# A change to a kernel

A Trainium2 kernel in raw Bass. Each change is traced through the code before it is run; then its result is given, and at the end why.

## The inputs

From the reference program:

~~~python
D_MODEL = 1024
BATCH = 1
SEQ = 512
DEPTH = 1
DEC_BATCH = 8
DEC_SEQ = 1
PAST_LEN = 4096
PAGE_SIZE = 128
HEAD_SIZE = 64
C_RWKV = D_MODEL // 2
N_RWKV_HEADS = C_RWKV // HEAD_SIZE
D_DECAY_LORA = 64
D_ICLR_LORA = 64
D_GATE_LORA = 128
GN_EPS = 64e-5
C_CONV = D_MODEL // 2
CONV_WIDTH = 31
N_MEM = 256
N_XHEADS = 4
XHEAD_DIM = D_MODEL // N_XHEADS
D_FF = -(-8 * D_MODEL // (3 * 256)) * 256
W_RWKV = 3 * C_RWKV + D_DECAY_LORA + D_ICLR_LORA + D_GATE_LORA
W_IN = W_RWKV + 2 * C_CONV + 2 * D_MODEL
NORM_EPS = 1e-6
LN_EPS = 1e-5
kernel_name = "rwkv7_conformer_gated_hybrid_step"
~~~

The reference program's inputs, by name, type and shape:

~~~text
x_prompt: float32 [1, 512, 1024]
x_sample: float32 [8, 1, 1024]
mem_prompt: float32 [1, 256, 1024]
state_rwkv: float32 [1, 8, 8, 64, 64]
state_shift: float32 [1, 8, 1792]
state_conv: float32 [1, 8, 30, 512]
cache_mem_k: float32 [1, 8, 256, 4, 256]
cache_mem_v: float32 [1, 8, 256, 4, 256]
w_in: float32 [1, 1024, 4864]
tshift_mu: float32 [1, 1792]
decay_w0: float32 [1, 512]
decay_w2: float32 [1, 64, 512]
iclr_a0: float32 [1, 512]
iclr_a2: float32 [1, 64, 512]
gate_g2: float32 [1, 128, 512]
k_k: float32 [1, 512]
k_a: float32 [1, 512]
r_k: float32 [1, 8, 64]
lnx_g: float32 [1, 512]
lnx_b: float32 [1, 512]
w_out_rwkv: float32 [1, 512, 1024]
glu_b: float32 [1, 1024]
conv_w: float32 [1, 31, 512]
conv_b: float32 [1, 512]
conv_ln_g: float32 [1, 512]
conv_ln_b: float32 [1, 512]
w_pw: float32 [1, 512, 1024]
b_pw: float32 [1, 1024]
merge_gate_b: float32 [1, 2048]
w_out: float32 [1, 1024, 1024]
g_mix_pre: float32 [1, 1024]
g_mix_post: float32 [1, 1024]
g_mem: float32 [1, 1024]
w_q: float32 [1, 1024, 1024]
w_k: float32 [1, 1024, 1024]
w_v: float32 [1, 1024, 1024]
w_o_x: float32 [1, 1024, 1024]
g_x_pre: float32 [1, 1024]
g_x_post: float32 [1, 1024]
g_ffn_pre: float32 [1, 1024]
g_ffn_post: float32 [1, 1024]
w_gate_up: float32 [1, 1024, 5632]
w_down: float32 [1, 2816, 1024]
~~~

## The kernel

This version passes the check below. Parts that the changes do not touch are left out, as marked.

~~~python
import concourse.bass as bass
from concourse import mybir
F32 = mybir.dt.float32
F32R = mybir.dt.float32r
ALU = mybir.AluOpType
ACT = mybir.ActivationFunctionType
AX = mybir.AxisListType
P = 128
D = 1024
KT = D // P
T = 512
B = 8
NT = T + B
HALF = NT // 2
C = 512
NP = C // P
HS = 64
NC = T // HS
# ... lines 19 to 38 left out
B_MIX = 54
B_OUT = 70
B_Q = 78
B_O = 86
B_UP = 94
B_DOWN = 138
N_BLOCKS = B_DOWN + 3 * KT
DOWN_KT = (8, 8, 6)
# ... lines 47 to 53 stand in the diff
N_STEPS = len(STEPS)
def emptied(engine, pair, upto):
    per_pair = sum(engine in e for _, _, e in STEPS)
    return pair * per_pair + sum(engine in e for _, _, e in STEPS[:upto])
def hybrid_step_kernel(nc, A, O):
# ... lines 59 to 63 left out
    def buf(name, shape, dt=F32):
        size = 4
        for n in shape[1:]:
            size *= n
        t = nc.alloc_sbuf_tensor_at(name, shape, dt, offset=cursor[0])
        cursor[0] += (size + 31) // 32 * 32
        assert cursor[0] <= nc.sbuf_usable_end, (name, cursor[0])
        return t
    ident = buf("ident", [P, P])
    stack_id = buf("stack_id", [P, HS])
    head_ones = buf("head_ones", [P, P])
    head_mean = buf("head_mean", [P, P])
# ... lines 76 to 83 left out
    w_raw = buf("w_raw", [P, RAW_SLOTS, KT, P])
    w_hi = buf("w_hi", [P, 2, KT, P], F32R)
    w_lo = buf("w_lo", [P, 2, KT, P], F32R)
    h_hi = buf("h_hi", [P, KT, NT], F32R)
    h_lo = buf("h_lo", [P, KT, NT], F32R)
# ... lines 89 to 114 left out
    tmp2 = buf("tmp2", [P, NT])
    kh = buf("kh", [P, NT])
    glu_sig = rs
    glu = buf("glu", [P, TAPS - 1 + NT])
    ar = buf("ar", [P, NC, 2, HS])
# ... lines 120 to 127 stand in the diff
    wg = buf("wg", [P, NC, 2 * HS])
    h_add = buf("h_add", [P, NC, HS])
    s_all = buf("s_all", [P, NC + 1, HS])
    pair_end = cursor[0]
    cursor[0] = shared
    x_tok = buf("x_tok", [P, T // P, D])
    xs_tok = buf("xs_tok", [B, D])
    x_fm = buf("x_fm", [P, KT, NT])
# ... lines 136 to 170 left out
    x_res = buf("x_res", [P, KT, NT])
# ... lines 172 to 205 left out
    ps = nc.alloc_psum_tensor("ps", [P, 8, 512], F32)
    def sem(name):
        return nc.alloc_semaphore(name)
# ... lines 209 to 215 stand in the diff
    x_taken_v, x_taken_a = sem("x_taken_v"), sem("x_taken_a")
    pair_consts, lora_landed = sem("pair_consts"), sem("lora_landed")
    norm_squares, norm_stats, norm_rsqrt = sem("norm_squares"), sem("norm_stats"), sem("norm_rsqrt")
    norm_scaled, norm_hi, norm_lo = sem("norm_scaled"), sem("norm_hi"), sem("norm_lo")
    class Norm:
        squares, stats, rsqrt, scaled, hi, lo = (norm_squares, norm_stats, norm_rsqrt, norm_scaled, norm_hi, norm_lo)
        def __init__(self, turn):
            self.turn, self.tiles = turn, KT * turn
    n_mix, n_mem, n_x, n_ffn = Norm(0), Norm(1), Norm(2), Norm(3)
    act_chain, dve_chain = sem("act_chain"), sem("dve_chain")
    counts = {"a": 0, "v": 0}
    def link_a(ins, n=1):
# ... lines 228 to 239 left out
    step_mm, step_v, step_a = sem("step_mm"), sem("step_v"), sem("step_a")
    def prm_col(name, i):
        at = 0
# ... lines 243 to 252 left out
    def dense(pe, b, s, x_hi, x_lo, kts=KT, k0=0, x0=0, width=HALF, parts=2, first=True, last=True,
              taken=None, x_ready=None, more=0):
        pe.wait_ge(w_lo_ready, b + 1 + more)
        if taken is not None:
            pe.wait_ge(out_taken[s], taken)
        for k in range(k0, k0 + kts):
            if x_ready is not None:
                pe.wait_ge(x_ready[0], x_ready[1] + k + 1)
            for n, (w, x) in enumerate(((w_hi, x_hi), (w_hi, x_lo), (w_lo, x_hi))):
                for a in range(parts):
                    mm = nc.tensor.matmul(ps[:, 2 * s + a, 0:width], w[:, b % 2, k, :],
                                          x[:, x0 + k, a * width:(a + 1) * width],
                                          start=(first and k == 0 and n == 0),
                                          stop=(last and k == block_kts(b) - 1 and n == 2))
        if k0 + kts == block_kts(b):
            mm.then_inc(block_done, 1)
    def block_kts(b):
        if B_MIX <= b < B_OUT:
            return KT // 2
        return DOWN_KT[(b - B_DOWN) % 3] if b >= B_DOWN else KT
    def split_hi(b, more=0, more4=0):
# ... lines 274 to 280 stand in the diff
            for a in range(parts):
                mm = nc.tensor.matmul(ps[:, 6 + a, 0:width], mean[:, :], src(k)[:, a * width:(a + 1) * width],
                                      start=(k == 0), stop=(k == tiles - 1))
            if k == tiles - 1:
                mm.then_inc(norm.stats, 1)
    def act_rsqrt(norm, out, src, eps_col):
        nc.scalar.wait_ge(norm.stats, norm.turn + 1)
        link_a(nc.scalar.activation(out, src, ACT.Ln, bias=eps_col))
        nc.scalar.activation(out, out, ACT.Exp, scale=-0.5).then_inc(norm.rsqrt, 1)
    def act_split(norm, src, hi, tiles=KT):
        for k in range(tiles):
            nc.scalar.wait_ge(norm.scaled, norm.tiles + k + 1)
            nc.scalar.activation(hi[:, k], src[:, k], ACT.Copy).then_inc(norm.hi, 1)
    def dve_scale_split(norm, x, scale, gain, tmp, lo, hi, tiles=KT):
        nc.vector.wait_ge(norm.rsqrt, norm.turn + 1)
        for k in range(tiles + 1):
# ... lines 297 to 299 left out
            if k:
                nc.vector.wait_ge(norm.hi, norm.tiles + k)
                nc.vector.tensor_tensor(lo[:, k - 1], tmp[:, k - 1], hi[:, k - 1].bitcast(F32), ALU.subtract
                                        ).then_inc(norm.lo, 1)
# ... lines 304 to 316 left out
    class Post:
        squares, added, stats, rsqrt, x_ready = post_squares, post_added, post_stats_mm, post_rsqrt, post_x_ready
        def __init__(self, turn, taken):
            self.turn, self.tiles, self.taken = turn, KT * turn, taken
    p_mix, p_x, p_ffn = Post(0, B_Q // 2), Post(1, B_UP // 2), Post(2, (B_DOWN + KT) // 2)
# ... lines 322 to 337 left out
    vec_turned, weighed, win_landed, win_turned = sem("vec_turned"), sem("weighed"), sem("win_landed"), sem("win_turned")
    x2_landed, x2_taken_a, x2_taken_v, x2_turned = sem("x2_landed"), sem("x2_taken_a"), sem("x2_taken_v"), sem("x2_turned")
    y_landed, y_ready, y_turn_a, y_turn_v = sem("y_landed"), sem("y_ready"), sem("y_turn_a"), sem("y_turn_v")
# ... lines 341 to 347 stand in the diff
        @block.sync
        def _(sp):
            def load(b, src, more=0, kts=KT):
                if not (isinstance(b, int) and b < RAW_SLOTS):
                    sp.wait_ge(w_lo_ready, b - RAW_SLOTS + 1 + more)
                sp.dma_start(w_raw[:, b % RAW_SLOTS, 0:kts], src).then_inc(w_landed[b % RAW_SLOTS], 16)
            for b in range(B_GB):
                load(b, w_in_v[:, :, in_column(b):in_column(b) + P])
            with sp.Fori(0, KT // 4) as i:
                for u in range(4):
                    load(B_GB + u, w_in_v[:, :, bass.ds(i * (4 * P) + (W_RWKV + 2 * C + D + P * u), P)], more=4 * i)
            for b0, name in ((B_K, "w_k"), (B_V, "w_v")):
                with sp.Fori(0, KT // 4) as i:
                    for u in range(4):
                        load(b0 + u, weight_view(name)[:, :, bass.ds(i * (4 * P) + P * u, P)], more=4 * i)
            with sp.Fori(0, KT // 2) as i:
                for u in range(4):
                    name = ("w_pw", "w_out_rwkv")[u % 2]
                    load(B_MIX + u, weight_view(name)[:, :, bass.ds(i * (2 * P) + P * (u // 2), P)],
                         more=4 * i, kts=KT // 2)
# ... lines 368 to 412 left out
            with sp.Fori(0, KT // 4) as i:
                for u in range(12):
                    kts, k0 = DOWN_KT[u % 3], sum(DOWN_KT[:u % 3])
                    load(B_DOWN + u, weight_view("w_down")[:, k0:k0 + kts, bass.ds(i * (4 * P) + P * (u // 3), P)],
                         more=12 * i, kts=kts)
            for j in range(4):
                (sp.wait_ge(y_turn_a, j // 2 + 1) if j % 2 == 0 else sp.wait_ge(y_turn_v, j // 2 + 1))
                sp.dma_start(y_prompt[0, P * j:P * j + P, :], y_tok[:, j]).then_inc(stored, 16)
            sp.wait_ge(y_turn_a, 3)
            sp.dma_start(y_sample[:, 0, :], ys_tok[:, :]).then_inc(stored, 16)
            sp.wait_ge(stored, 5 * 16)
            sp.wait_ge(state_stored, 6 * 16)
            sp.wait_ge(mem_stored, 32)
# ... lines 426 to 442 stand in the diff
                pool.affine_select(out=t[:, 0:HS], in_=t[:, 0:HS], compare_op=ALU.is_gt, fill=0.0, base=HS,
                                   pattern=[[0, HS]], channel_multiplier=-1).then_inc(consts_made, 1)
                pool.affine_select(out=t[:, HS:P], in_=t[:, HS:P], compare_op=ALU.is_ge, fill=0.0, base=-HS,
# ... lines 446 to 452 stand in the diff
                                   pattern=[[1, HS]], channel_multiplier=-1).then_inc(consts_made, 1)
                pool.affine_select(out=mask_t[r, 0, :], in_=mask_t[r, 0, :], compare_op=ALU.is_gt, fill=0.0, base=0,
# ... lines 455 to 467 stand in the diff
            def turn_rows(rows, extra, bank_of, landed, waits, done):
                for j in range(KT + 1):
                    waits(j)
                    if j == 0:
                        pe.wait_ge(landed, 32)
                    if j < KT:
                        for t in range(T // P):
                            mm = tr(ps[:, bank_of(j), P * t:P * t + P], rows[:, t, P * j:P * j + P], ident[:, :])
                    else:
                        for k in range(KT):
                            mm = tr(ps[:, bank_of(j), B * k:B * k + B], extra[:, P * k:P * k + P], ident[0:B, 0:B])
                    mm.then_inc(done, 1)
            def x_waits(taken_a, taken_v):
                def waits(j):
# ... lines 482 to 488 stand in the diff
            mm.then_inc(prm_turned, 1)
            pe.wait_ge(shift_landed, 16)
# ... lines 491 to 497 stand in the diff
            def small(out, lhsT, rhs, start=True, stop=True):
                return nc.tensor.matmul(out, lhsT, rhs, start=start, stop=stop)
            def lora_product(bank, w, x):
                for a in range(2):
                    mm = small(ps[:, bank + a, 0:HALF], w, x[:, a * HALF:(a + 1) * HALF])
                mm.then_inc(lora_mm, 1)
            def step(p, k):
                name, q, _ = STEPS[k]
# ... lines 506 to 508 left out
                else:
                    upto = k - 1 if k < N_LOCKSTEP else min(k, N_STEPS - 2)
                    pe.wait_ge(step_v, emptied("v", p, upto))
                    pe.wait_ge(step_a, emptied("a", p, upto))
                base = 4 + 2 * q if k < N_LOCKSTEP else 0
                if name == "chain":
                    bank, c = (4, 6)[q % 2], q
# ... lines 516 to 520 left out
                for j in range(4):
                    c = 4 * q + j
                    for h in range(2):
                        r = slice(HS * h, HS * h + HS)
                        wide = ps[r, base, 2 * HS * j:2 * HS * (j + 1)]
                        one = ps[r, base, HS * j:HS * (j + 1)]
                        if name == "gram_b":
                            mm = small(wide, bi[r, c, 0, :], ar[r, c, :, :])
                        elif name == "gram_k":
                            mm = small(wide, kt_fm[r, c, :], ar[r, c, :, :])
                        elif name == "gram_a":
                            mm = small(wide, ar[r, c, 0, :], bi[r, c, :, :])
                        elif name == "tok_kv":
                            small(wide[:, 0:HS], kh_fm[r, c, :], stack_id[r, :])
                            mm = small(wide[:, HS:2 * HS], xs[r, 2, HS * c:HS * (c + 1)], stack_id[r, :])
                        elif name == "tok_b":
                            mm = small(one, bh_fm[r, c, :], stack_id[r, :])
# ... lines 538 to 560 stand in the diff
            for p in range(NP):
                b0, cols = first_block(p), slice(P * p, P * p + P)
                if p:
                    pe.wait_ge(step_v, emptied("v", p, 0))
                    pe.wait_ge(step_a, emptied("a", p, 0))
                lora_product(4, lora_w[0:HS, cols], lora[0:HS, 0, :])
                lora_product(6, lora_w[HS:P, cols], lora[HS:P, 0, :])
                dense(pe, b0, b0 % 2, h_hi, h_lo, taken=b0 // 2)
# ... lines 569 to 572 left out
                lora_product(6, head_ones[:, :], tmp1)
# ... lines 574 to 582 left out
                for n in range(NC - 1):
                    step(p, N_LOCKSTEP + n)
                    take = parts[len(parts) * n // (NC - 1):len(parts) * (n + 1) // (NC - 1)]
# ... lines 586 to 593 left out
            pe.wait_ge(step_a, emptied("a", NP, 0))
            pe.wait_ge(step_v, emptied("v", NP, 0))
# ... lines 596 to 617 left out
            for j in range(2):
                if j == 1:
                    pe.wait_ge(n_mem.rsqrt, n_mem.turn + 1)
# ... lines 621 to 680 left out
            pe.wait_ge(out_taken[1], B_MIX // 2)
            pe.wait_ge(out_taken[0], B_MIX // 2)
            pe.wait_ge(gn_rsqrt, NP)
            for src, which in ((kt, 0), (v_fm, 1)):
                if which:
                    pe.wait_ge(k_tok_ready, 1)
                for m in range(2):
                    for k in range(KT):
                        at = KT * m + k
# ... lines 690 to 698 left out
            def post_stats(post):
                pe.wait_ge(post.added, post.tiles + KT)
# ... lines 701 to 703 left out
            def next_stats(post, norm):
                pe.wait_ge(post.rsqrt, post.turn + 1)
                pe_stats(norm, lambda k: y_buf[:, k], model_mean, KT)
            for m in range(KT):
                b = B_OUT + m
                dense(pe, b, b % 2, h_hi, h_lo, taken=b // 2, x_ready=(mixed_lo, 0) if m == 0 else None)
                if m == 3:
                    pe.wait_ge(v_tok_ready, 1)
                    turn_rows(x_tok2, xs_tok2, lambda j: 4 + j % 4, x2_landed, x_waits(x2_taken_a, x2_taken_v),
# ... lines 713 to 724 left out
            pe.wait_ge(n_x.rsqrt, n_x.turn + 1)
# ... lines 726 to 781 left out
            for m in range(KT):
                b = B_O + m
                dense(pe, b, b % 2, h_hi, h_lo, taken=b // 2)
                if m == 0:
                    for j in range(N_SHIFT):
                        mm = tr(ps[0:1 + B, 4 + j // 4, P * (j % 4):P * (j % 4) + P], p_last[:, j, :], ident[:, :])
                    mm.then_inc(state_turned, 1)
                if m == 1:
                    pe.wait_ge(shift_taken, 1)
                    for c in range(NP):
                        tr(ps[0:TAPS - 1, 4, P * c:P * c + P], glu_last[:, c, :], ident[:, :])
                        tr(ps[0:B, 5, P * c:P * c + P], glu_s[:, c, :], ident[:, :])
                        mm = tr(ps[0:HS, 6, P * c:P * c + P], s_final[:, c, :], ident[:, :])
                    mm.then_inc(state_turned, 1)
# ... lines 796 to 806 stand in the diff
                    b, o = B_DOWN + u, B_DOWN + u // 3
# ... lines 808 to 824 stand in the diff
            act.dma_start(x_tok[:, :, :], A["x_prompt"][0].rearrange("(t p) d -> p t d", p=P)).then_inc(x_landed, 16)
            act.dma_start(xs_tok[:, :], A["x_sample"][:, 0, :]).then_inc(x_landed, 16)
            at = 0
            for name, rows in VECTORS:
# ... lines 829 to 831 left out
                act.dma_start(p_rows[at:at + rows, 1, :], src).then_inc(prm_landed, 16)
                at += rows
            assert at == P
            act.dma_start(p_rows[0:N_SHIFT, 2, :], A["tshift_mu"][0].rearrange("(r p) -> r p", p=P)
                          ).then_inc(prm_landed, 16)
            act.dma_start(p_rows[0:TAPS * NP, 0, :], A["conv_w"][0].rearrange("t (c p) -> (t c) p", p=P)
# ... lines 838 to 843 stand in the diff
            act.wait_ge(x_turned, KT + 1)
            go(x_fm[:, :, T:NT], ps[:, 0, 0:KT * B].rearrange("p (k b) -> p k b", b=B), ACT.Copy).then_inc(x_taken_a, 1)
            act.wait_ge(x_taken_a, KT // 2 + 1)
# ... lines 847 to 853 stand in the diff
            act.dma_start(lora_w[0:HS, :], A["decay_w2"][0]).then_inc(lora_landed, 16)
            act.dma_start(lora_w[HS:P, :], A["iclr_a2"][0]).then_inc(lora_landed, 16)
            act.dma_start(gate_w[:, :], A["gate_g2"][0]).then_inc(lora_landed, 16)
            act.wait_ge(pair_consts, 1)
            act.wait_ge(prm_ready, 1)
            def tile_out(b, j, tile):
                act.wait_ge(block_done, b + 1)
                go(two(p_ext[:, j, 1:1 + NT]), out_view(b % 2), ACT.Copy).then_inc(out_taken[b % 2], 1)
# ... lines 862 to 868 stand in the diff
                if b == 2:
                    go(lora[0:HS, 0], lora[0:HS, 0], ACT.Tanh).then_inc(lora_ready, 1)
                    go(lora[:, 1], lora[:, 1], ACT.Sigmoid).then_inc(lora_ready, 1)
            def gate_out(b, dst, col):
                act.wait_ge(block_done, b + 1)
                go(two(dst), out_view(b % 2), ACT.Sigmoid, bias=col).then_inc(out_taken[b % 2], 1)
            def step_out(p, k):
                name, q, engines = STEPS[k]
# ... lines 877 to 879 left out
                cs, base = slice(4 * q, 4 * q + 4), 4 + 2 * q
                wide = ps[:, base, :].rearrange("p (c n) -> p c n", c=4)
                one = ps[:, base, 0:4 * HS].rearrange("p (c n) -> p c n", c=4)
# ... lines 883 to 895 stand in the diff
                    ins = go(h_add[:, cs, :], one, ACT.Copy)
                elif name == "y":
                    ins = go(y_fm[:, p, 4 * HS * q:4 * HS * (q + 1)], ps[:, 5 + 2 * q, 0:4 * HS], ACT.Copy)
                ins.then_inc(step_a, 1)
            for p in range(NP):
                b0 = first_block(p)
# ... lines 902 to 907 left out
                split_hi(b0 + 1)
# ... lines 909 to 911 left out
                go(two(g_fm[:, p]), ps[:, 4:6, 0:HALF], ACT.Copy).then_inc(lora_taken, 1)
# ... lines 913 to 915 left out
                act.wait_ge(out_taken[b0 % 2], b0 // 2 + 1)
# ... lines 917 to 944 left out
            act.wait_ge(step_v, emptied("v", NP, 0))
            act.wait_ge(step_a, emptied("a", NP, 0))
# ... lines 947 to 955 left out
            go(mem_fm[:, :, :], ps[:, 4:8, :].rearrange("p b (k n) -> p (b k) n", k=2), ACT.Copy).then_inc(mem_taken, 1)
# ... lines 957 to 962 left out
            go(vt1[:, :, :], ps[0:B, 4:8, :], ACT.Copy).then_inc(vec_taken, 1)
# ... lines 964 to 968 left out
            go(vt2[:, :, :], ps[0:B, 4:6, :], ACT.Copy).then_inc(vec_taken, 1)
# ... lines 970 to 993 left out
            act.wait_ge(n_mem.lo, n_mem.tiles + KT)
            link_a(go(two(rs[:, :]), ps[:, 6:8, 0:HALF], ACT.Ln, bias=eps[:, 2:3]))
            go(rs[:, :], rs[:, :], ACT.Exp, scale=-0.5).then_inc(ln_rsqrt, 1)
            def key_out(m):
                b = B_K + m
                act.wait_ge(block_done, b + 1)
                go(kt[:, m], ps[:, 2 * (b % 2), 0:MEM], ACT.Copy).then_inc(out_taken[b % 2], 1)
# ... lines 1001 to 1006 left out
            for c in range(NP):
                go(h_hi[:, c], conv_y[:, c], ACT.Copy).then_inc(conv_hi, 1)
# ... lines 1009 to 1042 left out
            for j in range(NP):
                act.wait_ge(rwkv_made, j + 1)
                go(h_hi[:, NP + j], y_fm[:, j], ACT.Copy).then_inc(rwkv_hi, 1)
            key_out(7)
            with act.Fori(0, KT // 4) as i:
                for u in range(4):
                    b = B_V + u
                    split_hi(b + 1, more=4 * i, more4=i)
                    act.wait_ge(block_done, b + 1 + 4 * i)
                    go(v_fm[:, bass.ds(4 * i + u, 1)], ps[:, 2 * (b % 2), 0:MEM], ACT.Copy).then_inc(out_taken[b % 2], 1)
            act.wait_ge(ss_stored, 16)
            act.wait_ge(mem_back, 1)
            go(k_tok[:, :, :].rearrange("p m d -> p (m d)"), ps[:, 4:8, :].rearrange("p b n -> p (b n)"), ACT.Copy
# ... lines 1056 to 1064 stand in the diff
            for m in range(KT):
                act.wait_ge(merged, m + 1)
                go(h_hi[:, m], gate_b[:, m], ACT.Copy).then_inc(mixed_hi, 1)
# ... lines 1068 to 1070 left out
            def post_square(post, o, done, m):
                act.wait_ge(block_done, done)
                if m >= 2:
                    act.wait_ge(post.added, post.tiles + m - 1)
                go(two(sq_tmp[:, m % 2]), out_view(o % 2), ACT.Square).then_inc(post.squares, 1)
            def x_squares(post, norm):
                for k in range(KT):
                    act.wait_ge(post.x_ready, post.tiles + k + 1)
                    go(y_buf[:, k], x_res[:, k], ACT.Square).then_inc(norm.squares, 1)
# ... lines 1080 to 1102 left out
            go(q_tok[:, :], ps[0:B, 0:2, :].rearrange("p a n -> p (a n)"), ACT.Copy).then_inc(q_taken, 1)
# ... lines 1104 to 1111 left out
            def take_prob_t(h):
# ... lines 1113 to 1115 left out
                go(prob_t[:, :, :], ps[:, 0:2, :], ACT.Copy).then_inc(prob_t_ready, 1)
            def o_high(h):
                act.wait_ge(weighed, h + 1)
                go(h_hi[:, 2 * h:2 * h + 2, 0:T], ps[:, 2:4, :], ACT.Copy).then_inc(o_hi, 1)
# ... lines 1120 to 1134 left out
            for m in range(KT):
                split_hi(B_O + m + 1)
                if m == 1:
                    act.wait_ge(state_turned, 1)
                    go(shift_out[:, :, :], ps[0:1 + B, 4:8, :].rearrange("p b (j n) -> p (b j) n", n=P)[:, 0:N_SHIFT],
                       ACT.Copy).then_inc(shift_taken, 1)
# ... lines 1141 to 1171 left out
            for m in range(KT):
                for j in range(3):
                    if B_DOWN + 3 * m + j + 1 < N_BLOCKS:
                        split_hi(B_DOWN + 3 * m + j + 1)
                post_square(p_ffn, B_DOWN + m, B_DOWN + 3 * m + 3, m)
            act_rsqrt(p_ffn, two(rs[:, :]), ps[:, 6:8, 0:HALF], eps[:, 0:1])
            for j in (0, 2):
                act.wait_ge(y_turns, j + 1)
                go(y_tok[:, j].rearrange("p (a n) -> p a n", a=2), ps[:, 2 * j:2 * j + 2, :], ACT.Copy).then_inc(y_turn_a, 1)
            act.wait_ge(y_turns, 5)
            go(ys_tok[:, :].rearrange("p (a n) -> p a n", a=2), ps[0:B, 0:2, :], ACT.Copy).then_inc(y_turn_a, 1)
        @block.vector
# ... lines 1184 to 1197 stand in the diff
            dve.wait_ge(n_mix.lo, n_mix.tiles + KT)
            dve.wait_ge(shift_turned, 1)
            dve.wait_ge(consts_made, N_CONSTS)
# ... lines 1201 to 1205 left out
            link_v(V.tensor_copy(bi[:, :, 1, :], stack_id[:, :].unsqueeze(1).to_broadcast([P, NC, HS])))
            V.tensor_copy(eps_copy[:, :], eps[:, :]).then_inc(pair_consts, 1)
            def shift_mix(dst, tiles, prev_s):
                n = len(tiles)
                tt(dst[:, 0:n, 0:T], p_ext[:, 0:n, 0:T], p_ext[:, 0:n, 1:1 + T], ALU.subtract)
# ... lines 1211 to 1216 left out
            def conv_tap(p, t):
                src, w = glu[:, t:t + T], prm[:, 0, NP * t + p:NP * t + p + 1]
                if t == 0:
                    link_v(ts(conv_y[:, p, 0:T], src, w, prm_col("conv_b", p), ALU.mult, ALU.add))
                else:
                    link_v(stt(conv_y[:, p, 0:T], src, w, conv_y[:, p, 0:T], ALU.mult, ALU.add))
            def step_out(p, k):
                name, q, engines = STEPS[k]
# ... lines 1225 to 1227 left out
                if name == "chain":
                    tt(s_all[:, q + 1, :], ps[:, (4, 6)[q % 2], 0:HS], h_add[:, q, :], ALU.add).then_inc(step_v, 1)
                    return
                cs, base = slice(4 * q, 4 * q + 4), 4 + 2 * q
                wide = ps[:, base, :].rearrange("p (c n) -> p c n", c=4)
# ... lines 1233 to 1242 stand in the diff
                        c = 4 * q + j
                        last = e_dec[:, HS * c + HS - 1:HS * c + HS]
                        ins = stt(wg[:, c, HS:2 * HS], stack_id[:, :], last, wide[:, j, HS:2 * HS], ALU.mult, ALU.add)
                ins.then_inc(step_v, 1)
            def chunks(ap):
                return ap.rearrange("p (c t) -> p c t", t=HS)
            for p in range(NP):
                b0 = first_block(p)
# ... lines 1251 to 1257 left out
                tt(sig[:, 0:T], cum[:, :], sig[:, 0:T], ALU.subtract).then_inc(cum_ready, 1)
# ... lines 1259 to 1261 left out
                link_v(stt(kh[:, :], kh[:, :], 1.0, k, ALU.add, ALU.mult))
                stt(tmp2[:, :], r, prm_col("r_k", p), kh[:, :], ALU.mult, ALU.mult).then_inc(rk_ready, 1)
# ... lines 1264 to 1267 left out
                link_v(tt(tmp1[:, :], kkn[:, :], iclr[:, :], ALU.mult))
                dve.wait_ge(lora_mm, 5 * p + 5)
                tt(two(bonus[:, p]), ps[:, 4:6, 0:HALF], two(v), ALU.mult).then_inc(bonus_taken, 1)
                dve.wait_ge(decays_ready, p + 1)
                stt(ar[:, :, 0, :], chunks(kkn[:, 0:T]), -1.0, chunks(sig[:, 0:T]), ALU.mult, ALU.mult)
                tt(ar[:, :, 1, :], chunks(xs[:, 0, 0:T]), chunks(e_dec[:, :]), ALU.mult)
                tt(bi[:, :, 0, :], chunks(tmp1[:, 0:T]), chunks(cum[:, :]), ALU.mult)
# ... lines 1275 to 1281 stand in the diff
                V.tensor_copy(s_vec[:, 3, p, :], tmp1[:, T:NT])
                V.tensor_copy(s_vec[:, 5, p, :], xs[:, 2, T:NT]).then_inc(fm_ready, 1)
                dve.wait_ge(block_done, b0 + 2)
                dve.wait_ge(out_taken[b0 % 2], b0 // 2 + 1)
                stt(two(glu[:, TAPS - 1:TAPS - 1 + NT]), out_view((b0 + 1) % 2), prm_col("glu_b", p), two(glu_sig[:, :]),
                    ALU.add, ALU.mult).then_inc(out_taken[(b0 + 1) % 2], 1)
                dve.wait_ge(out_taken[(b0 + 1) % 2], (b0 + 1) // 2 + 1)
                V.tensor_copy(glu_last[:, p, :], glu[:, T:T + TAPS - 1])
                link_v(V.tensor_copy(glu_s[:, p, :], glu[:, T + TAPS - 1:]))
                V.tensor_copy(eps_copy[:, :], eps[:, :]).then_inc(val_taken, 1)
# ... lines 1292 to 1298 stand in the diff
                assert tap == TAPS
                for n in range(N_LOCKSTEP, N_STEPS):
                    step_out(p, n)
                dve.wait_ge(step_v, emptied("v", p, N_STEPS))
                link_v(V.tensor_copy(s_final[:, p, :], s_all[:, NC, :]))
# ... lines 1304 to 1309 left out
            for c in range(NP):
                w = prm[:, 0, c:NP * TAPS:NP].unsqueeze(1).to_broadcast([P, B, TAPS])
# ... lines 1312 to 1318 left out
            dve.wait_ge(n_mem.lo, n_mem.tiles + KT)
# ... lines 1320 to 1332 left out
            V.tensor_reduce(vs_y[:, :], ss_tmp[:, :, :], AX.X, ALU.add).then_inc(ys_made, 1)
            dve.wait_ge(ln_mean, 1)
            for c in range(NP):
                tt(two(conv_y[:, c]), two(conv_y[:, c]), ps[:, 4:6, 0:HALF], ALU.subtract).then_inc(ln_centred, 1)
# ... lines 1337 to 1341 left out
            for c in range(NP):
                dve.wait_ge(conv_hi, c + 1)
                tt(h_lo[:, c], conv_y[:, c], h_hi[:, c].bitcast(F32), ALU.subtract).then_inc(conv_lo, 1)
# ... lines 1345 to 1352 left out
            def gn_scale(j):
# ... lines 1354 to 1358 left out
                tt(y_fm[:, j], y_fm[:, j], g_fm[:, j], ALU.mult).then_inc(rwkv_made, 1)
# ... lines 1360 to 1367 left out
            for j in range(NP):
                dve.wait_ge(rwkv_hi, j + 1)
                tt(h_lo[:, NP + j], y_fm[:, j], h_hi[:, NP + j].bitcast(F32), ALU.subtract).then_inc(rwkv_lo, 1)
# ... lines 1371 to 1374 left out
            with dve.Fori(0, KT // 2) as i:
                for j in range(2):
                    ga = gate_a[:, bass.ds(2 * i + j, 1)].rearrange("p o (a b) -> p (o a) b", a=2)
                    gb = gate_b[:, bass.ds(2 * i + j, 1)].rearrange("p o (a b) -> p (o a) b", a=2)
                    m_no, taken = B_MIX + 2 * j, B_MIX // 2 + j + 1
# ... lines 1380 to 1383 left out
                    tt(ga, out_view(1), ga, ALU.mult).then_inc(out_taken[1], 1)
                    dve.wait_ge(out_taken[0], taken + 2 * i)
                    dve.wait_ge(out_taken[1], taken + 2 * i)
                    tt(gb, ga, gb, ALU.add).then_inc(merged, 1)
            dve.wait_ge(merged, KT)
            for m in range(KT):
                dve.wait_ge(mixed_hi, m + 1)
                tt(h_lo[:, m], gate_b[:, m], h_hi[:, m].bitcast(F32), ALU.subtract).then_inc(mixed_lo, 1)
            def post_take(post, o, m):
                dve.wait_ge(post.squares, post.tiles + m + 1)
                V.tensor_copy(two(y_buf[:, m]), out_view(o % 2)).then_inc(out_taken[o % 2], 1)
                if m:
                    dve.wait_ge(post.added, post.tiles + m)
# ... lines 1397 to 1400 left out
            def post_add(post, gain):
                dve.wait_ge(post.rsqrt, post.turn + 1)
                dve.wait_ge(out_taken[0], post.taken)
                dve.wait_ge(out_taken[1], post.taken)
                for k in range(KT):
                    link_v(stt(y_buf[:, k], y_buf[:, k], prm_col(gain, k), rs[:, :], ALU.mult, ALU.mult))
                    tt(x_res[:, k], x_res[:, k], y_buf[:, k], ALU.add).then_inc(post.x_ready, 1)
            for m in range(KT):
                post_take(p_mix, B_OUT + m, m)
                if m == 3:
                    for j in range(1, KT, 2):
                        dve.wait_ge(x2_turned, j + 1)
                        V.tensor_copy(x_res[:, j, 0:T], ps[:, 4 + j % 4, :]).then_inc(x2_taken_v, 1)
# ... lines 1414 to 1416 left out
            dve.wait_ge(p_mix.x_ready, p_mix.tiles + KT)
# ... lines 1418 to 1490 left out
            dve.wait_ge(p_x.x_ready, p_x.tiles + KT)
            dve_scale_split(n_ffn, x_res, rs[:, :], "g_ffn_pre", y_buf, h_lo, h_hi)
            with dve.Fori(0, FT // 2) as i:
                for j in range(2):
# ... lines 1495 to 1499 left out
                    tt(two(f_tmp[:, j]), out_view(1), two(silu[:, :]), ALU.mult).then_inc(out_taken[1], 1)
                    dve.wait_ge(out_taken[1], B_UP // 2 + j + 1 + 2 * i)
                    dve.wait_ge(f_hi_ready, 2 * i + j + 1)
                    at = bass.ds(2 * i + j, 1)
                    tt(f_lo[:, at].rearrange("p o n -> p (o n)"), f_tmp[:, j],
                       f_hi[:, at].rearrange("p o n -> p (o n)").bitcast(F32), ALU.subtract).then_inc(f_lo_ready, 1)
# ... lines 1506 to 1508 left out
            for j in (1, 3):
                dve.wait_ge(y_turns, j + 1)
# ... lines 1511 to 1530 left out
~~~

## The check

Each version is built for the chip and then run in the instruction-level simulator with its race detector on. The run must end, and the outputs must be finite and agree with the reference within bounds. A version can fail by a data race, a semaphore race, a deadlock, NaN or inf, wrong values, a read of memory that it has not written, or a refusal by the build. The simulator fills memory that was never written with NaN and refuses most reads of bytes that still belong to an earlier tile.

## Change 1, to the kernel above

~~~diff
--- before.py
+++ after.py
@@ -47,7 +47,7 @@
 RAW_SLOTS = 4
 STEP_ENGINES = [("gram_b", "v"), ("gram_k", "v"), ("gram_a", "v"), ("tok_kv", "a"), ("tok_b", "a"), ("akv", "a"),
                 ("dbl0", "va"), ("dbl1", "va"), ("dbl2", "va"), ("dbl3", "va"), ("dbl4", "va"), ("dbl5", "v"),
-                ("pw", "v"), ("h", "a")]
+                ("apply", "a"), ("pw", "v"), ("h", "a")]
 STEPS = [(name, q, e) for name, e in STEP_ENGINES for q in range(2)]
 N_LOCKSTEP = len(STEPS)
 STEPS += [("chain", c, "v") for c in range(1, NC)] + [("y", q, "a") for q in range(2)]
@@ -120,8 +120,8 @@
     bi = buf("bi", [P, NC, 2, HS])
     kt_fm = buf("kt_fm", [P, NC, HS])
     bh_fm = buf("bh_fm", [P, NC, HS])
-    kh_fm = buf("kh_fm", [P, NC, HS])
-    g1 = buf("g1", [P, NC, 3 * HS])
+    kh_fm = tmp2[:, 0:T].rearrange("p (c n) -> p c n", n=HS)
+    g1 = buf("g1", [P, NC, 4 * HS])
     g2 = buf("g2", [P, NC, 2 * HS])
     axb = buf("axb", [P, NC, 3 * HS])
     kv_tok = buf("kv_tok", [P, NC, 2 * HS])
@@ -209,7 +209,7 @@
     w_landed = [sem(f"w_landed{i}") for i in range(RAW_SLOTS)]
     w_hi_ready, w_lo_ready, block_done = sem("w_hi_ready"), sem("w_lo_ready"), sem("block_done")
     out_taken = [sem("out_taken0"), sem("out_taken1")]
-    consts_made = sem("consts_made")
+    ident_made, consts_made = sem("ident_made"), sem("consts_made")
     x_landed, prm_landed, shift_landed = sem("x_landed"), sem("prm_landed"), sem("shift_landed")
     prm_turned, shift_turned, x_turned = sem("prm_turned"), sem("shift_turned"), sem("x_turned")
     prm_ready, xs_turned, xs_taken = sem("prm_ready"), sem("xs_turned"), sem("xs_taken")
@@ -274,7 +274,8 @@
         nc.scalar.wait_ge(w_landed[b % RAW_SLOTS], 16 * (b // RAW_SLOTS + 1) + 16 * more4)
         if b >= 2:
             nc.scalar.wait_ge(block_done, b - 1 + more)
-        nc.scalar.activation(w_hi[:, b % 2], w_raw[:, b % RAW_SLOTS], ACT.Copy).then_inc(w_hi_ready, 1)
+        kts = block_kts(b)
+        nc.scalar.activation(w_hi[:, b % 2, 0:kts], w_raw[:, b % RAW_SLOTS, 0:kts], ACT.Copy).then_inc(w_hi_ready, 1)
     def pe_stats(norm, src, mean, tiles, width=HALF, parts=2):
         for k in range(tiles):
             nc.tensor.wait_ge(norm.squares, norm.tiles + k + 1)
@@ -341,7 +342,7 @@
     y_turned, y_turns, ys_made, ys_stored = sem("y_turned"), sem("y_turns"), sem("ys_made"), sem("ys_stored")
     cache_landed = [sem(f"cache_landed{i}") for i in range(CACHE_SLOTS)]
     q_landed = [sem("q_landed0"), sem("q_landed1")]
-    N_CONSTS = 25
+    N_CONSTS = 23
     def ln_buf(j):
         return (ln_tmp, ln_mu)[j % 2][:, :]
     with nc.Block() as block:
@@ -426,17 +427,19 @@
             sp.wait_ge(ss_stored, 16)
         @block.gpsimd
         def _(pool):
-            for t, v in ((ident, 0.0), (stack_id, 0.0), (head_ones, 1.0), (head_mean, 1.0 / HS),
+            pool.memset(ident[:], 0.0).then_inc(ident_made, 1)
+            pool.wait_ge(ident_made, 1)
+            pool.affine_select(out=ident[:, :], in_=ident[:, :], compare_op=ALU.not_equal, fill=1.0, base=0,
+                               pattern=[[-1, P]], channel_multiplier=1).then_inc(ident_made, 1)
+            for t, v in ((stack_id, 0.0), (head_ones, 1.0), (head_mean, 1.0 / HS),
                          (model_mean, 1.0 / D), (conv_mean, 1.0 / C), (mask_s, 1.0), (mask_t, 1.0)):
                 pool.memset(t[:], v).then_inc(consts_made, 1)
             for j, v in enumerate((NORM_EPS, GN_EPS, LN_EPS, LN_HALF)):
                 pool.memset(eps[:, j:j + 1], v).then_inc(consts_made, 1)
-            pool.wait_ge(consts_made, 12)
-            pool.affine_select(out=ident[:, :], in_=ident[:, :], compare_op=ALU.not_equal, fill=1.0, base=0,
-                               pattern=[[-1, P]], channel_multiplier=1).then_inc(consts_made, 1)
+            pool.wait_ge(consts_made, 11)
             pool.affine_select(out=stack_id[:, :], in_=stack_id[:, :], compare_op=ALU.not_equal, fill=1.0, base=0,
                                pattern=[[-1, HS]], channel_multiplier=1).then_inc(consts_made, 1)
-            pool.wait_ge(consts_made, 14)
+            pool.wait_ge(consts_made, 12)
             pool.affine_select(out=stack_id[:, :], in_=stack_id[:, :], compare_op=ALU.not_equal, fill=1.0, base=-HS,
                                pattern=[[-1, HS]], channel_multiplier=1).then_inc(consts_made, 1)
             for t in (head_ones, head_mean):
@@ -446,7 +449,7 @@
                                    pattern=[[0, HS]], channel_multiplier=1).then_inc(consts_made, 1)
             for h in range(2):
                 r = slice(HS * h, HS * h + HS)
-                pool.wait_ge(consts_made, 19 + 3 * h)
+                pool.wait_ge(consts_made, 17 + 3 * h)
                 pool.affine_select(out=mask_s[r, 0, :], in_=mask_s[r, 0, :], compare_op=ALU.is_gt, fill=0.0, base=0,
                                    pattern=[[1, HS]], channel_multiplier=-1).then_inc(consts_made, 1)
                 pool.affine_select(out=mask_s[r, 1, :], in_=mask_s[r, 1, :], compare_op=ALU.is_ge, fill=0.0, base=0,
@@ -455,13 +458,16 @@
                                    pattern=[[-1, HS]], channel_multiplier=1).then_inc(consts_made, 1)
             def split_lo(b, more=0):
                 pool.wait_ge(w_hi_ready, b + 1 + more)
-                pool.tensor_tensor(w_lo[:, b % 2], w_raw[:, b % RAW_SLOTS], w_hi[:, b % 2].bitcast(F32),
+                kts = block_kts(b)
+                pool.tensor_tensor(w_lo[:, b % 2, 0:kts], w_raw[:, b % RAW_SLOTS, 0:kts], w_hi[:, b % 2, 0:kts].bitcast(F32),
                                    ALU.subtract).then_inc(w_lo_ready, 1)
+            pool.wait_ge(consts_made, N_CONSTS)
             split_lo(0)
             split_lo(1)
-            with pool.Fori(0, (N_BLOCKS - 2) // RAW_SLOTS) as i:
-                for u in range(RAW_SLOTS):
-                    split_lo(2 + u, more=RAW_SLOTS * i)
+            for b0, end, u_step in ((2, B_MIX, 4), (B_MIX, B_OUT, 4), (B_OUT, B_DOWN, 4), (B_DOWN, N_BLOCKS, 12)):
+                with pool.Fori(0, (end - b0) // u_step) as i:
+                    for u in range(u_step):
+                        split_lo(b0 + u, more=u_step * i)
         @block.tensor
         def _(pe):
             tr = nc.tensor.transpose
@@ -482,7 +488,8 @@
                     if j >= 4:
                         pe.wait_ge(taken_a if j % 2 == 0 else taken_v, (j - 4) // 2 + 1)
                 return waits
-            pe.wait_ge(consts_made, N_CONSTS)
+            pe.wait_ge(ident_made, 2)
+            turn_rows(x_tok, xs_tok, lambda j: j % 4, x_landed, x_waits(x_taken_a, x_taken_v), x_turned)
             pe.wait_ge(prm_landed, 16 * (len(VECTORS) + 2))
             for j, n in enumerate((TAPS * NP, P, N_SHIFT)):
                 mm = tr(ps[:, 4, P * j:P * j + n], p_rows[0:n, j, :], ident[0:n, 0:n])
@@ -491,7 +498,7 @@
             for j in range(N_SHIFT):
                 mm = tr(ps[:, 5, B * j:B * j + B], shift_rows[:, P * j:P * j + P], ident[0:B, 0:B])
             mm.then_inc(shift_turned, 1)
-            turn_rows(x_tok, xs_tok, lambda j: j % 4, x_landed, x_waits(x_taken_a, x_taken_v), x_turned)
+            pe.wait_ge(consts_made, N_CONSTS)
             pe_stats(n_mix, lambda k: h_fm[:, k], model_mean, KT)
             for b in range(5):
                 dense(pe, b, b % 2, h_hi, h_lo, taken=b // 2 if b >= 2 else None, x_ready=(n_mix.lo, n_mix.tiles) if b == 0 else None)
@@ -538,23 +545,26 @@
                         elif name == "akv":
                             mm = small(one, g2[r, c, 0:HS], kv_tok[r, c, HS:2 * HS])
                         elif name == "dbl5":
+                            mm = small(wide[:, 0:HS], axb[r, c, 0:HS], g1[r, c, 0:HS])
+                        elif name.startswith("dbl"):
+                            if name == "dbl0":
+                                small(wide[:, HS:2 * HS], axb[r, c, 0:HS], g1[r, c, HS:2 * HS])
+                            else:
+                                small(wide, axb[r, c, 0:HS], g1[r, c, 0:2 * HS])
+                            mm = small(ps[r, base + 1, HS * j:HS * (j + 1)], g1[r, c, HS:2 * HS], axb[r, c, 0:HS])
+                        elif name == "apply":
                             mm = small(wide, g1[r, c, 0:HS], axb[r, c, HS:3 * HS])
-                        elif name.startswith("dbl"):
-                            small(wide, g1[r, c, 0:HS], axb[r, c, HS:3 * HS])
-                            other = ps[r, base + 1, 2 * HS * j:2 * HS * (j + 1)]
-                            small(other[:, 0:HS], g1[r, c, 0:HS], axb[r, c, 0:HS])
-                            mm = small(other[:, HS:2 * HS], axb[r, c, 0:HS], g1[r, c, 0:HS])
                         elif name == "pw":
-                            mm = small(wide, axb[r, c, HS:2 * HS], g1[r, c, HS:3 * HS])
+                            mm = small(wide, axb[r, c, HS:2 * HS], g1[r, c, 2 * HS:4 * HS])
                         elif name == "h":
-                            small(one, g1[r, c, 2 * HS:3 * HS], axb[r, c, 2 * HS:3 * HS], stop=False)
+                            small(one, g1[r, c, 3 * HS:4 * HS], axb[r, c, 2 * HS:3 * HS], stop=False)
                             mm = small(one, kv_tok[r, c, 0:HS], kv_tok[r, c, HS:2 * HS], start=False)
                         elif name == "y":
                             out = ps[r, 5 + 2 * q, HS * j:HS * (j + 1)]
                             if c:
                                 small(out, s_all[r, c, :], wg[r, c, 0:HS], stop=False)
                             small(out, kv_tok[r, c, HS:2 * HS], g2[r, c, HS:2 * HS], start=(c == 0), stop=False)
-                            mm = small(out, axb[r, c, 2 * HS:3 * HS], g1[r, c, HS:2 * HS], start=False)
+                            mm = small(out, axb[r, c, 2 * HS:3 * HS], g1[r, c, 2 * HS:3 * HS], start=False)
                 mm.then_inc(step_mm, 1)
             pe.wait_ge(lora_landed, 48)
             pe.wait_ge(lora_ready, 2)
@@ -796,11 +806,11 @@
             pe.wait_ge(state_taken, 1)
             post_stats(p_x)
             next_stats(p_x, n_ffn)
-            pe.wait_ge(n_ffn.lo, n_ffn.tiles + KT)
             with pe.Fori(0, FT // 2) as i:
                 for u in range(4):
                     b = B_UP + u
-                    dense(pe, b, b % 2, h_hi, h_lo, taken=b // 2 + 2 * i, more=4 * i)
+                    dense(pe, b, b % 2, h_hi, h_lo, taken=b // 2 + 2 * i, more=4 * i,
+                          x_ready=(n_ffn.lo, n_ffn.tiles) if u == 0 else None)
             pe.wait_ge(f_lo_ready, FT)
             with pe.Fori(0, KT // 4) as i:
                 for u in range(12):
@@ -808,17 +818,18 @@
                     dense(pe, b, o % 2, f_hi, f_lo, kts=DOWN_KT[u % 3], x0=sum(DOWN_KT[:u % 3]), first=(u % 3 == 0),
                           last=(u % 3 == 2), taken=o // 2 + 2 * i if u % 3 == 0 else None, more=12 * i)
             post_stats(p_ffn)
-            pe.wait_ge(p_ffn.x_ready, p_ffn.tiles + KT)
-            for j in range(T // P + 1):
-                for k in range(KT):
-                    if j < T // P:
-                        bank = 2 * j + k // 4
-                        mm = tr(ps[:, bank, P * (k % 4):P * (k % 4) + P], x_res[:, k, P * j:P * j + P], ident[:, :])
-                    else:
-                        if k == 0:
-                            pe.wait_ge(y_turn_a, 1)
-                        mm = tr(ps[0:B, k // 4, P * (k % 4):P * (k % 4) + P], x_res[:, k, T:NT], ident[:, :])
-                mm.then_inc(y_turns, 1)
+            pe.wait_ge(p_ffn.rsqrt, p_ffn.turn + 1)
+            for k in range(KT):
+                pe.wait_ge(p_ffn.x_ready, p_ffn.tiles + k + 1)
+                for j in range(T // P):
+                    mm = tr(ps[:, 2 * j + k // 4, P * (k % 4):P * (k % 4) + P], x_res[:, k, P * j:P * j + P],
+                            ident[:, :])
+                    if k == KT - 1:
+                        mm.then_inc(y_turns, 1)
+            pe.wait_ge(y_turn_a, 1)
+            for k in range(KT):
+                mm = tr(ps[0:B, k // 4, P * (k % 4):P * (k % 4) + P], x_res[:, k, T:NT], ident[:, :])
+            mm.then_inc(y_turns, 1)
         @block.scalar
         def _(act):
             go = nc.scalar.activation
@@ -838,6 +849,8 @@
                           ).then_inc(prm_landed, 16)
             act.dma_start(shift_rows[:, :], A["state_shift"][0]).then_inc(shift_landed, 16)
             act.dma_start(o_conv_s[0][:, 0:TAPS - 2, :], A["state_conv"][0][:, 1:TAPS - 1, :]).then_inc(state_stored, 16)
+            split_hi(0)
+            split_hi(1)
             for j in range(0, KT, 2):
                 act.wait_ge(x_turned, j + 1)
                 go(x_fm[:, j, 0:T], ps[:, j % 4, :], ACT.Copy).then_inc(x_taken_a, 1)
@@ -847,7 +860,6 @@
             act.wait_ge(x_taken_v, KT // 2)
             for k in range(KT):
                 go(h_fm[:, k], x_fm[:, k], ACT.Square).then_inc(n_mix.squares, 1)
-            split_hi(0)
             act_rsqrt(n_mix, two(rs[:, :]), ps[:, 6:8, 0:HALF], eps[:, 0:1])
             act_split(n_mix, h_fm, h_hi)
             act.wait_ge(n_mix.lo, n_mix.tiles + KT)
@@ -862,7 +874,8 @@
                 act.wait_ge(out_taken[b % 2], b // 2 + 1)
                 go(p_last[:, tile, :], p_ext[:, j, T:1 + NT], ACT.Copy).then_inc(tile_ready, 1)
             for b in range(5):
-                split_hi(b + 1)
+                if b:
+                    split_hi(b + 1)
                 if b == 2:
                     act.wait_ge(lora_in, 1)
                 tile_out(b, (0, 1, 0, 1, 2)[b], (12, 13, 0, 4, 8)[b])
@@ -883,13 +896,13 @@
                 if name == "tok_kv":
                     ins = go(kv_tok[:, cs, :], wide, ACT.Copy)
                 elif name == "tok_b":
-                    ins = go(g1[:, cs, 2 * HS:3 * HS], one, ACT.Copy)
+                    ins = go(g1[:, cs, 3 * HS:4 * HS], one, ACT.Copy)
                 elif name == "akv":
                     ins = go(axb[:, cs, 2 * HS:3 * HS], one, ACT.Copy)
                 elif name.startswith("dbl"):
-                    other = ps[:, base + 1, :].rearrange("p (c n) -> p c n", c=4)
-                    go(axb[:, cs, 0:HS], other[:, :, 0:HS], ACT.Copy)
-                    ins = go(g1[:, cs, 0:HS], other[:, :, HS:2 * HS], ACT.Copy)
+                    ins = go(axb[:, cs, 0:HS], ps[:, base + 1, 0:4 * HS].rearrange("p (c n) -> p c n", c=4), ACT.Copy)
+                elif name == "apply":
+                    ins = go(axb[:, cs, HS:3 * HS], wide, ACT.Copy)
                 elif name == "h":
                     if q == 0:
                         go(s_all[:, 1, :], ps[:, base, 0:HS], ACT.Copy)
@@ -1056,9 +1069,11 @@
                ).then_inc(k_tok_ready, 1)
             act.wait_ge(k_tok_ready, 1)
             act.dma_start(o_memk[0, 0].rearrange("(m p) h d -> p m (h d)", p=P), k_tok[:, :, :]).then_inc(mem_stored, 16)
-            with act.Fori(0, KT // 2) as i:
+            with act.Fori(0, KT // 2 - 1) as i:
                 for u in range(4):
                     split_hi(B_MIX + 1 + u, more=4 * i, more4=i)
+            for b in range(B_OUT - 3, B_OUT + 1):
+                split_hi(b)
             act.wait_ge(v_tok_ready, 1)
             act.dma_start(o_memv[0, 0].rearrange("(m p) h d -> p m (h d)", p=P), v_tok[:, :, :]).then_inc(mem_stored, 16)
             act.wait_ge(block_done, B_OUT)
@@ -1184,14 +1199,14 @@
         def _(dve):
             V = nc.vector
             stt, tt, ts = V.scalar_tensor_tensor, V.tensor_tensor, V.tensor_scalar
+            for j in range(1, KT, 2):
+                dve.wait_ge(x_turned, j + 1)
+                V.tensor_copy(x_fm[:, j, 0:T], ps[:, j % 4, :]).then_inc(x_taken_v, 1)
+            dve.wait_ge(prm_ready, 1)
             dve.wait_ge(prm_turned, 1)
             V.tensor_copy(prm[:, 0, 0:TAPS * NP], ps[:, 4, 0:TAPS * NP])
             V.tensor_copy(prm[:, 1, :], ps[:, 4, P:2 * P])
             V.tensor_copy(prm[:, 2, 0:N_SHIFT], ps[:, 4, 2 * P:2 * P + N_SHIFT]).then_inc(prm_ready, 1)
-            for j in range(1, KT, 2):
-                dve.wait_ge(x_turned, j + 1)
-                V.tensor_copy(x_fm[:, j, 0:T], ps[:, j % 4, :]).then_inc(x_taken_v, 1)
-            dve.wait_ge(prm_ready, 1)
             dve.wait_ge(x_taken_a, KT // 2 + 1)
             dve.wait_ge(x_taken_v, KT // 2)
             dve_scale_split(n_mix, x_fm, rs[:, :], "g_mix_pre", h_fm, h_lo, h_hi)
@@ -1233,10 +1248,18 @@
                 mask = {"gram_b": mask_s, "gram_k": mask_s, "gram_a": mask_t}.get(name)
                 dst = {"gram_b": g1, "gram_k": g2, "gram_a": axb}.get(name)
                 if mask is not None:
+                    if name == "gram_a":
+                        dve.wait_ge(step_v, emptied("v", p, q + 1))
+                        tt(g1[:, cs, 0:HS], g1[:, cs, HS:2 * HS],
+                           stack_id[:, :].unsqueeze(1).to_broadcast([P, 4, HS]), ALU.add)
                     m = mask[:, :, :].rearrange("p a n -> p (a n)").unsqueeze(1).to_broadcast([P, 4, 2 * HS])
-                    ins = tt(dst[:, cs, 0:2 * HS], wide, m, ALU.mult)
+                    at = HS if name == "gram_b" else 0
+                    ins = tt(dst[:, cs, at:at + 2 * HS], wide, m, ALU.mult)
                 elif name.startswith("dbl"):
-                    ins = tt(axb[:, cs, HS:3 * HS], wide, axb[:, cs, HS:3 * HS], ALU.add)
+                    if name != "dbl0":
+                        ins = tt(g1[:, cs, 0:HS], wide[:, :, 0:HS], g1[:, cs, 0:HS], ALU.add)
+                    if name != "dbl5":
+                        ins = V.tensor_copy(g1[:, cs, HS:2 * HS], wide[:, :, HS:2 * HS])
                 elif name == "pw":
                     tt(wg[:, cs, 0:HS], wide[:, :, 0:HS], ar[:, cs, 1, :], ALU.add)
                     for j in range(4):
@@ -1275,7 +1298,7 @@
                 link_v(tt(kt_fm[:, :, :], chunks(kh[:, 0:T]), chunks(cum[:, :]), ALU.mult))
                 whole = chunks(e_dec[:, :])[:, :, HS - 1:HS].to_broadcast([P, NC, HS])
                 tt(bh_fm[:, :, :], bi[:, :, 0, :], whole, ALU.mult)
-                tt(kh_fm[:, :, :], kt_fm[:, :, :], whole, ALU.mult)
+                tt(kh_fm, kt_fm[:, :, :], whole, ALU.mult)
                 V.tensor_copy(s_vec[:, 0, p, :], xs[:, 0, T:NT])
                 V.tensor_copy(s_vec[:, 1, p, :], kh[:, T:NT])
                 ts(s_vec[:, 2, p, :], kkn[:, T:NT], -1.0, None, ALU.mult)
@@ -1292,7 +1315,7 @@
                 tap = 0
                 for n in range(N_LOCKSTEP):
                     step_out(p, n)
-                    take = 3 if STEPS[n][0] in ("dbl0", "dbl1", "dbl2", "dbl3", "dbl4") else 1 if n == 0 else 0
+                    take = 2 if STEPS[n][0][:3] in ("dbl", "app") or STEPS[n] == ("gram_a", 1, "v") else int(n == 0)
                     for t in range(tap, tap + take):
                         conv_tap(p, t)
                     tap += take
~~~

### Trace

1. The hunks, in order.
- STEPS gains `("apply", "a")`, so N_LOCKSTEP goes from 28 to 30.
- `kh_fm` becomes a view of `tmp2[:, 0:T]`; `g1` grows to 4*HS columns.
- New semaphore `ident_made`; `N_CONSTS` goes from 25 to 23; the GpSimd constants are renumbered.
- `split_hi` and `split_lo` copy only `kts` tiles; the `split_lo` loops are regrouped.
- TensorE turns x (banks 0-3) before the prm rows (bank 4) and shift rows (bank 5).
- The doubling products are rewritten (banks 4+2q, 5+2q), with evacuations on ScalarE and VectorE.
- The FFN wait moves into `dense`; the final transposes are reordered.
- ScalarE does `split_hi(0)` and `split_hi(1)` early; the B_MIX split loop is peeled.
- VectorE's start is reordered around `prm_ready`, `prm_turned` and `x_taken_v`.
- Conv taps are redistributed.

2. Constants count. Seven memsets and four eps memsets give 11, matching `wait_ge(consts_made, 11)`. The first stack_id select gives 12, the second 13, and two selects on each of head_ones and head_mean give 17. For h=0 the wait is 17 and three selects give 20; for h=1 the wait is 20 and the total is 23 = N_CONSTS. `ident` has its own memset (1), wait, select (2), and TensorE waits for 2. `model_mean` and eps are first used behind TensorE's later `wait_ge(consts_made, N_CONSTS)`. Closed.

3. Space. `g1` grows by 8*64*4 = 2048 bytes per partition and `kh_fm` gives back 8*64*4 = 2048. Net zero.

4. Is `tmp2` still being read when `kh_fm` overwrites it? `tmp2` feeds the bonus product in banks 4-5. VectorE has `dve.wait_ge(lora_mm, 5 * p + 5)` before its bonus multiply, and the `kh_fm` write comes after that. For the next pair, `dve.wait_ge(step_v, emptied("v", p, N_STEPS))` follows the chain steps, whose products come after tok_kv in TensorE's order. Some lora lines are left out; the order of the reuse rests partly on left-out lines.

5. The algebra of the doubling. gram_b puts the masked M^T in `g1[HS:2HS]` and the r-gram in `g1[2HS:3HS]`; gram_a puts M in `axb[0:HS]` and makes S = I + M^T in `g1[0:HS]`. That addition waits for `emptied("v", p, q + 1)`, which covers gram_b of index q.
- dbl0 forms (M^T)^2 with lhsT = M, and M^2 in bank base+1 with lhsT = M^T.
- dbl1 adds (M^2)^T S to S and squares again; dbl5 uses M^32. S then covers powers 0 to 63, enough for a strictly triangular 64 by 64 block.
- apply gives S^T times `axb[HS:3HS]`, the former result.

pw, h and y read columns shifted by HS, matching the new writers.

6. Order of those steps. dbl0 q=0 has k=12, upto=11, so steps 0 to 10 are emptied; that includes gram_a and akv for q=0. apply q=0 has k=24, upto=23, covering dbl5 q=0 at index 22. pw q=0 has k=26, upto=25, covering apply at 24. VectorE reads bank base and ScalarE bank base+1, so the two readers do not share a bank. Closed.

7. Taps: dbl has 12 entries and apply 2, at 2 taps each, giving 28; gram_a q=1 gives 2, n=0 gives 1. The total is 31, the convolution width, as the old 10*3+1 was.

8. `split_lo` loops: 13 trips cover blocks 2-53, 4 cover 54-69, 17 cover 70-137, 2 cover 138-161. Steps of 4 and 12 preserve b%4, and 12 preserves the DOWN_KT phase. In `split_hi`, three trips cover 55-66 and the python loop covers 67-70. The V loop reaches block 54 with the kts of block 50, that is 8; tiles 4-7 hold block 50's old, written weights, and `split_lo` and `dense` use only 0-3 of it. Closed.

9. ScalarE start: `split_hi(0)` and `split_hi(1)` wait only on `w_landed[0]` and `w_landed[1]`, whose loads the sync queue issues without a wait. The loop then skips b=0, so block 1 is split once. Closed.

10. VectorE start. The question is whether each wait can still be met in the new order. The new stream is:
- for j = 1, 3, 5, 7: `dve.wait_ge(x_turned, j + 1)`, copy, `x_taken_v`;
- `dve.wait_ge(prm_ready, 1)`;
- `dve.wait_ge(prm_turned, 1)`;
- three prm copies, the last with `.then_inc(prm_ready, 1)`.

In the old order the copies and that increment came first, and the wait on `prm_ready` after them. The diff moves the wait ahead of the increment, on the same engine.

11. Values by hand. TensorE turns j = 0..3 freely; j = 4 to 7 need `x_taken_a` and `x_taken_v` at 1 and 2, which both engines supply. VectorE's four copies finish with `x_taken_v` = 4. It then waits for `prm_ready` at 1, with the semaphore at 0. TensorE goes on to raise `prm_turned` to 1, but the wait in front does not look at it. The only printed increment of `prm_ready` is the one on `V.tensor_copy(prm[:, 2, 0:N_SHIFT], ...)`, behind the wait. The Trainium skill gives VectorE a strict FIFO queue, so the later copy cannot pass the blocked wait.

12. Could another engine raise `prm_ready`? The printed writes of `prm` are these three copies, and ScalarE only waits, with `act.wait_ge(prm_ready, 1)`. A second increment in an unseen line would have to announce prm before VectorE writes it; nothing printed suggests one. VectorE stays blocked, so `dve_scale_split` never runs; ScalarE's `act_rsqrt` may finish, then `n_mix.lo` stays at 0 and ScalarE and TensorE stop as well.

13. Remaining places. The FFN `x_ready` waits for `n_ffn.lo` k+1 on u=0, reaching KT within that block. The final transposes put k on the outside, wait `p_ffn.rsqrt` and each `x_ready`, and raise `y_turns` to 4 and then 5, with `y_turn_a` before reuse of banks 0-1. No fault met there.

14. Weighing. The algebra, counts and aliasing close. The self-wait on `prm_ready` is certain on every schedule and is met near the start, before any output can be formed. The forecast is that the run stops with VectorE waiting for an increment that stands behind its own wait.

Verdict before the run: it deadlocks (chance of passing: 3 in 100).

### Result

The version deadlocked.

~~~text
DeadlockException: Deadlock detected!
simulate(): machine quiescent with 49 timeline(s) still parked — deadlock:
  core 0 I-171: parked on SemWait { wait: SyncWait { sync_type: semaphore, id: 105, ant_name: Some("w_lo_ready"), wait_mode: sem_ge_imm, wait_value: Some(3), wait_reg: None }, receive_overhead_ns: 0 }
  core 0 I-734: parked on SemWait { wait: SyncWait { sync_type: semaphore, id: 104, ant_name: Some("w_hi_ready"), wait_mode: sem_ge_reg, wait_value: None, wait_reg: Some("Pool_tmp_731") }, receive_overhead_ns: 35 }
  core 0 I-8018: parked on SemWait { wait: SyncWait { sync_type: semaphore, id: 127, ant_name: Some("norm_scaled"), wait_mode: sem_ge_imm, wait_value: Some(1), wait_reg: None }, receive_overhead_ns: 8 }
[cut]
~~~

## Trying a fix

Steps 10 and 11 found this self-wait on `prm_ready`. ScalarE's `norm_scaled` at 1 is starved directly; Pool's `w_hi_ready` and the `w_lo_ready` at 3, likely sync's load of block 6, follow. The wait belongs behind the third `prm` copy.

~~~diff
--- before.py
+++ after.py
@@ -1203,9 +1203,9 @@
                 dve.wait_ge(x_turned, j + 1)
                 V.tensor_copy(x_fm[:, j, 0:T], ps[:, j % 4, :]).then_inc(x_taken_v, 1)
-            dve.wait_ge(prm_ready, 1)
             dve.wait_ge(prm_turned, 1)
             V.tensor_copy(prm[:, 0, 0:TAPS * NP], ps[:, 4, 0:TAPS * NP])
             V.tensor_copy(prm[:, 1, :], ps[:, 4, P:2 * P])
             V.tensor_copy(prm[:, 2, 0:N_SHIFT], ps[:, 4, 2 * P:2 * P + N_SHIFT]).then_inc(prm_ready, 1)
+            dve.wait_ge(prm_ready, 1)
             dve.wait_ge(x_taken_a, KT // 2 + 1)
             dve.wait_ge(x_taken_v, KT // 2)
~~~

TensorE raises `prm_turned` after turning x, so VectorE can copy `prm`, raise `prm_ready` and then pass its own wait before `dve_scale_split` reads the gains. No count or space changes. The risk is a second fault behind the early stop: the `tmp2` reuse rests on left-out lines, and the doubling and the new split loops have not run. Their printed orders and counts close, so a pass is likely. Chance of passing: 85 in 100.

The patched version passed the check.

The run passed, and the patch cures the fault: of the change only the place of this one wait is altered, the x copies still come before the `prm` copies, and no wait is added. It confirms the start order and that nothing behind it fails this check, though it tests no hunk alone; the patched version was not run on a chip. The reading of `w_lo_ready` as the load of block 6 stays likely, not shown. No other printed place needs the mend.

## Why change 1 failed

The deciding rule is the code's order of wait and increment on one engine: a wait whose only increment stands behind it in the same stream can never be met. Before the change the `prm` copies and their increment came first, and that order protected these lines.

A chip would hang too: the Trainium skill's hang guide lists unsatisfiable semaphore waits as a cause of kernel hangs. Not run there.

The trace in hindsight. The forecast before the first run was right, and steps 10 and 11 decided it; both hold. Step 12 rested on left-out lines for the absence of a second increment of `prm_ready`; the deadlock, and the pass after only the wait was moved, settle that doubt. Its prediction that ScalarE stops on missing work from VectorE fits the message. Step 4 relied partly on left-out lines for the reuse of `tmp2`; the patched version keeps that aliasing and passed. The constants, new doubling, taps and block loops of steps 2 and 5 to 8 also stand in it. The trace named no second fault, and the run showed none.

To carry over. When a change reorders waits and work at the start of one engine's stream, check for each wait that the count it asks for can be reached without an increment that comes later in that same stream.
